# A change to a kernel

A Trainium2 kernel in raw Bass. Each change is traced through the code before it is run; then its result is given, and at the end why.

## The inputs

From the reference program:

~~~python
D_MODEL = 1024
BATCH = 1
SEQ = 512
DEPTH = 1
N_META = 16
EPS = 1e-6
DA_HEADS = 4
DA_HEAD_DIM = 64
DA_V_DIM = 2 * DA_HEAD_DIM
DA_WIDTH = DA_HEADS * DA_V_DIM
ROPE_THETA = 500000.0
ROPE_DIM = DA_HEAD_DIM // 4
Q_BLOCK = 128
GLA_HEADS = 4
GLA_DK = 64
GLA_DV = 128
GLA_WIDTH = GLA_HEADS * GLA_DV
GLA_GATE_RANK = 16
GLA_TAU = 16.0
GLA_CHUNK = 64
MIX_WIDTH = DA_WIDTH + GLA_WIDTH
IN_SIZES = (DA_HEADS * 2 * DA_HEAD_DIM, DA_HEADS * 2 * DA_HEAD_DIM, DA_WIDTH, GLA_HEADS * GLA_DK, GLA_HEADS * GLA_DK, GLA_WIDTH, GLA_WIDTH, GLA_GATE_RANK, GLA_GATE_RANK)
IN_WIDTH = sum(IN_SIZES)
PEER_HEADS = 8
PEER_NKEYS = 128
PEER_EXPERTS = PEER_NKEYS * PEER_NKEYS
PEER_KEY_DIM = 128
PEER_TOPK = 16
PEER_BLOCK = 256
POOL_WINDOWS = (2, 4, 8, 16)
N_POOL_GROUPS = 4
D_POOL = D_MODEL // 2
POOL_GROUP = D_POOL // N_POOL_GROUPS
N_HEADS = 8
D_LAT = D_MODEL // 8
N_IDX_HEADS = 8
D_IDX = 32
INDEX_SCALE = (N_IDX_HEADS ** -0.5) * (D_IDX ** -0.5)
ATTN_SCALE = D_LAT ** -0.5
def setup_inputs(seed=0):
    out = dict(first_inputs(seed))
    for name, value in second_inputs(seed + 1).items():
        if name != "x":
            out[name + "_2"] = value
    return out
def setup_inputs(seed=0):
    import zlib
    import numpy as np
    out = dict(_drawn_inputs(seed))
    spreads = {}
    factors = {'gla_norm_w': 2.697, 'b_gate_2': 8.0, 'kv_norm_g_2': 3.579}
    for name, (base, spread) in spreads.items():
        noise = np.random.default_rng([zlib.crc32(name.encode()), seed]).standard_normal(out[name].shape)
        drawn = base * np.exp(spread * noise) if base else spread * noise
        out[name] = jnp.asarray(drawn.astype(out[name].dtype))
    for name, factor in factors.items():
        out[name] = (out[name] * factor).astype(out[name].dtype)
    return out
~~~

## The kernel

This version passes the check below. Parts that the changes do not touch are left out, as marked.

~~~python
import collections
import itertools
import math
from contextlib import ExitStack
import numpy as np
import concourse.bass as bass
from concourse import mybir
F32 = mybir.dt.float32
F32R = mybir.dt.float32r
BF16 = mybir.dt.bfloat16
U32 = mybir.dt.uint32
ALU = mybir.AluOpType
ACT = mybir.ActivationFunctionType
AX = mybir.AxisListType
P = 128
D = 1024
KD = D // P
T = 512
NT = T // P
META = 16
TM = META + T
HM = TM // 2
BANK = 512
NBANK = 8
SLAB = 2
SLOTS = 4
EPS = 1e-6
NEG = -3.0e38
FILL = -1.0e30
DA_HEADS, DA_DIM, DA_V = 4, 64, 128
# ... lines 31 to 34 left out
GLA_HEADS, GLA_DK, GLA_DV, GLA_TAU, CHUNK, RANK = 4, 64, 128, 16.0, 64, 16
NCHUNK = T // CHUNK
CONSTS = {}
def _const_layout():
    at = 0
    for name, width in (("ident", P), ("causal", P), ("causal_fill", P), ("iota", P), ("sum_f", P + 2),
                        ("sum_b", P + 2), ("sum_m", META), ("keep_f", GLA_HEADS * P), ("keep_b", GLA_HEADS * P),
                        ("cos", (NT + 1) * 8 * HALF), ("sin", (NT + 1) * 8 * HALF)):
# ... lines 43 to 59 left out
    half = np.arange(2)[None, :] * CHUNK
# ... lines 61 to 80 left out
    def __init__(self, eng, sem):
        self.eng, self.sem, self.n = eng, sem, 0
        self.turn, self.per_turn = None, 0
# ... lines 84 to 89 left out
        self.turn, self.per_turn, self.start = turn, per_turn, self.n
# ... lines 91 to 93 left out
        self.turn = None
SEMAPHORES = []
class Scope:
    def __init__(self, nc, ctx, name):
        self.nc, self.ctx, self.name = nc, ctx, name
    def sb(self, name, shape, dt=F32, side="left"):
        return self.ctx.enter_context(self.nc.sbuf_tensor(f"{self.name}_{name}", shape, dt, side=side))
    def sem(self, name):
        sem = self.nc.alloc_semaphore(f"{self.name}_{name}")
        SEMAPHORES.append(sem)
        return sem
# ... lines 105 to 107 left out
    def __init__(self, s, side="left", row=BANK):
        self.raw = s.sb("w_raw", [P, SLOTS, SLAB, BANK], side=side)
        self.hi = s.sb("w_hi", [P, SLOTS, SLAB, row], F32R, side=side)
        self.lo = s.sb("w_lo", [P, SLOTS, SLAB, row], F32R, side=side)
        self.next = 0
        self.landed = [s.sem(f"w_landed{k}") for k in range(SLOTS)]
        self.raw_free = s.sem("w_raw_free")
        self.hi_ready = s.sem("w_hi_ready")
        self.lo_ready = s.sem("w_lo_ready")
        self.slot_free = s.sem("w_slot_free")
# ... lines 118 to 121 left out
    def load(self, sp, n, slot, src, parts=None):
        sp.wait_ge(self.raw_free, n + 1)
        width = src.shape[2]
        sp.dma_start(self.raw[:, slot, :src.shape[1], :width], src).then_inc(self.landed[slot], 16)
    def round_hi(self, act, n, slot, turn, width=BANK, rows=SLAB):
# ... lines 127 to 130 left out
    def take_lo(self, pool, n, slot, width=BANK, rows=SLAB):
# ... lines 132 to 149 left out
def weight_slab(w, s, c0, width=BANK, rows=SLAB):
    return w.rearrange("(k p) n -> p k n", p=P)[:, SLAB * s:SLAB * s + rows, bass.ds(c0, width)]
AHEAD, REST = slice(0, SLOTS - 1), slice(SLOTS - 1, None)
class Gemm:
    def __init__(self, s, ring, bank, name="", banks=NBANK):
        self.ring, self.bank, self.banks = ring, bank, banks
        self.tile_done, self.bank_free = s.sem(name + "tile_done"), s.sem(name + "bank_free")
        self.slab0, self.tile0 = ring.next, 0
    def plan(self, blocks, turns=1):
# ... lines 159 to 166 left out
            b["tile0"] = tile
# ... lines 168 to 175 left out
        self.ring.next = self.slab0
# ... lines 177 to 180 left out
        return self.banks + b["tile0"] + len(b["ms"])
# ... lines 182 to 184 left out
        self.slab0, self.tile0 = at
        self.ring.next = self.slab0
        return found
    def on_sync(self, sp, b, turn=0, part=slice(None)):
# ... lines 189 to 191 left out
    def on_scalar(self, act, b, turn=0, part=slice(None)):
        for i in range(b["slabs"])[part]:
            n = b["slab0"] + i
            self.ring.round_hi(act, n + turn * b["per"][0], n % SLOTS,
                               n // SLOTS + turn * (b["per"][0] // SLOTS), b["width"])
    def on_gpsimd(self, pool, b, turn=0, part=slice(None)):
# ... lines 198 to 200 left out
    def on_tensor(self, pe, b, turn=0, between=None, ready=None):
        ring = self.ring
        for i in range(b["slabs"]):
            n = b["slab0"] + i
            pe.wait_ge(ring.lo_ready, n + 1 + turn * b["per"][0])
            for kk in range(SLAB):
# ... lines 207 to 210 left out
                for j, m in enumerate(b["ms"]):
                    n_tile = b["tile0"] + j
# ... lines 213 to 216 left out
                    wh, wl = ring.hi[:, n % SLOTS, kk, :], ring.lo[:, n % SLOTS, kk, :]
# ... lines 218 to 229 left out
    def take(self, eng, b, use, turn=0):
        for j, m in enumerate(b["ms"]):
            n = b["tile0"] + j
            eng.wait_ge(self.tile_done, n + 1 + turn * b["per"][1])
            use(j, m, self.bank[:, n % self.banks, :]).then_inc(self.bank_free, 1)
class RowStats:
    def __init__(self, s, rows, meta, name="n_", junk=None):
        self.rows, self.meta, self.width = rows, meta, rows.shape[2]
        self.tiles = NT + (meta is not None)
        self.order = list(range(self.tiles))
        self.junk = s.sb(name + "junk", [P, self.width]) if junk is None else junk
        self.ss, self.root = s.sb(name + "ss", [P, NT + 1]), s.sb(name + "root", [P, NT + 1])
        self.rstd = s.sb(name + "rstd", [P, NT + 1])
        self.squared, self.meaned, self.rooted = s.sem(name + "squared"), s.sem(name + "mean"), s.sem(name + "root")
    def tile(self, t):
        return (self.rows[:, t, :], P) if t < NT else (self.meta[:, :], META)
    def on_scalar(self, act, ready):
        for j in range(self.tiles + 1):
            if j < self.tiles:
                t = self.order[j]
                ready(act, t)
                if j:
                    act.wait_ge(self.squared, j)
                src, n = self.tile(t)
                act.activation(self.junk[0:n, :], src, ACT.Square, accum_out=self.ss[0:n, t:t + 1])\
                    .then_inc(self.squared, 1)
            if j:
                t = self.order[j - 1]
                n = self.tile(t)[1]
                act.wait_ge(self.meaned, j)
                act.activation(self.root[0:n, t:t + 1], self.ss[0:n, t:t + 1], ACT.Sqrt).then_inc(self.rooted, 1)
    def on_vector(self, dve, chain, use, front=None):
        for j in range(self.tiles + 1):
            if j < self.tiles:
                t = self.order[j]
                if front:
                    front(t)
                n = self.tile(t)[1]
                dve.wait_ge(self.squared, j + 1)
                dve.tensor_scalar(self.ss[0:n, t:t + 1], self.ss[0:n, t:t + 1], 1.0 / self.width, EPS, ALU.mult,
                                  ALU.add).then_inc(self.meaned, 1)
            if j:
                t = self.order[j - 1]
                n = self.tile(t)[1]
# ... lines 274 to 285 stand in the diff
        self.scaled, self.turned = s.sem("n_scaled"), s.sem("n_turned")
        self.hi_done, self.done = s.sem("n_hi"), s.sem("n_done")
        if meta_first:
            self.stats.order = [NT] + list(range(NT))
            self.meta_turned, self.meta_done = s.sem("n_meta_turned"), s.sem("n_meta_done")
        off = META if meta is not None else 0
        self.cols = slice(off, off + T)
    def on_scalar(self, act, ready, between=None, after_1=None):
        self.stats.on_scalar(act, ready)
        if between:
            between()
        if self.gain_landed is not None:
            act.wait_ge(self.gain_landed, 16)
        for k in range(KD):
            act.wait_ge(self.turned, k + 1)
            act.activation(self.hi[:, k, self.cols], self.bank[:, (k + self.turn) % NBANK, :], ACT.Copy,
                           scale=self.gain[:, k:k + 1]).then_inc(self.hi_done, 1)
            if k == 1 and after_1:
                after_1()
    def on_vector(self, dve, chain, between=None, front=None):
        def scale(t):
            src, n = self.stats.tile(t)
            dve.tensor_scalar(self.xs[0:n, t, :], src, self.stats.rstd[0:n, t:t + 1], None, ALU.mult)\
                .then_inc(self.scaled, 1)
        self.stats.on_vector(dve, chain, scale, front)
        if between:
            between()
        if self.gain_landed is not None:
            dve.wait_ge(self.gain_landed, 16)
        if self.meta_first:
            dve.wait_ge(self.meta_turned, 1)
            self.take_meta(dve, chain, NBANK - 1).then_inc(self.meta_done, 1)
        for k in range(KD):
            dve.wait_ge(self.hi_done, k + 1)
            dve.scalar_tensor_tensor(self.lo[:, k, self.cols], self.bank[:, (k + self.turn) % NBANK, :], self.gain[:, k:k + 1],
                                     self.hi[:, k, self.cols].bitcast(F32), ALU.mult, ALU.subtract)\
                .then_inc(self.done, 1)
        if self.meta is not None and not self.meta_first:
            dve.wait_ge(self.turned, KD + 1)
            self.take_meta(dve, chain, 0).then_inc(self.done, 1)
    def take_meta(self, dve, chain, b):
        src = self.bank[:, b, 0:KD * META].rearrange("p (k m) -> p k m", k=KD)
        gain = self.gain[:, :].unsqueeze(2).to_broadcast([P, KD, META])
# ... lines 329 to 334 left out
    def on_tensor(self, pe):
        def turn_token(t, k):
            last = pe.transpose(self.bank[:, (k + self.turn) % NBANK, t * P:(t + 1) * P],
                                self.xs[:, t, k * P:(k + 1) * P], self.ident)
            if t == NT - 1:
                last.then_inc(self.turned, 1)
        def turn_meta(b):
            for k in range(KD):
                last = pe.transpose(self.bank[:, b, k * META:(k + 1) * META],
                                    self.xs[0:META, NT, k * P:(k + 1) * P], self.ident[0:META, 0:META])
            return last
        if self.meta_first:
            pe.wait_ge(self.scaled, 1)
            turn_meta(NBANK - 1).then_inc(self.meta_turned, 1)
        for t in range(NT):
            pe.wait_ge(self.scaled, t + 1 + self.meta_first)
            for k in range(KD - self.meta_first):
                turn_token(t, k)
        if self.meta_first:
            pe.wait_ge(self.meta_done, 1)
            for t in range(NT):
                turn_token(t, KD - 1)
        elif self.meta is not None:
            pe.wait_ge(self.scaled, NT + 1)
            pe.wait_ge(self.done, 1)
            turn_meta(0).then_inc(self.turned, 1)
def phase_project_1(nc, bank, const, io, life):
    with ExitStack() as ctx:
        s = Scope(nc, ctx, "p1")
        FW, BW = 0, 1
        GK = GLA_HEADS * GLA_DK
        L = life
        tokens_at = -(-nc.sbuf_base // 32) * 32 + 4 * META
        xh, xl = s.sb("xh", [P, KD, TM], F32R), s.sb("xl", [P, KD, TM], F32R)
        gain = s.sb("gain", [P, KD])
        line_up(s, tokens_at)
        ring = WeightRing(s, row=TM)
        gemm = Gemm(s, ring, bank, banks=5)
        SIDE = 5
        w2 = s.sb("w2", [P, 2 * GK])
# ... lines 375 to 385 left out
        S = {n: s.sem(n) for n in names}
        lam_in, lam_prod, lam_sum, lam = (L[n] for n in ("lam_in", "lam_prod", "lam_sum", "lam"))
        ident = const[:, CONSTS["ident"][0]:CONSTS["ident"][1]]
# ... lines 389 to 399 left out
                w2_bias = f.sb("w2_bias", [P, 2 * GK])
# ... lines 401 to 407 left out
        rows96 = slice(96, 96 + 2 * RANK)
        tiles = [(t, P) for t in range(NT)] + [(NT, META)]
# ... lines 410 to 416 left out
        def part(kind, c0, width, meta, dst, dst_meta, f0=0):
            return dict(kind=kind, slab=lambda i, turn: weight_slab(io["w_in"], i, c0, width), width=width,
                        ktiles=KD, x=rows if kind == "rows" else columns, meta=meta, dst=dst, dst_meta=dst_meta,
                        f0=f0)
        zT_b, gq_b, gk_b, gv_b, q_b, k_b, v_b, gr_b = blocks = gemm.plan([
            part("columns", 2976, P, True, L["zT"], None),
            part("columns", 1536, GK, True, L["gqk"], None), part("columns", 1536 + GK, GK, True, L["gqk"], None, 2),
            part("rows", 2048, BANK, True, L["gv"], L["gv_m"]), part("rows", 0, BANK, False, L["q"], None),
            part("rows", 512, BANK, True, L["k"], L["k_m"]), part("rows", 1024, BANK, True, L["v"], L["v_m"]),
            part("rows", 2560, BANK, False, L["gr"], None)])
# ... lines 427 to 456 left out
        def _(pool):
# ... lines 458 to 461 left out
        def _(act):
# ... lines 463 to 502 left out
            act.activation(kmT[:, :], bank[0:META, SIDE + 1, 0:GK], ACT.Copy).then_inc(S["k_taken"], 1)
            act.wait_ge(S["decayed"], 1)
            for i in range(4):
# ... lines 506 to 512 left out
                for n in (2 * i, 2 * i + 1):
                    d, cp, half = chunk_units[n]
# ... lines 515 to 526 left out
            act.wait_ge(gemm.bank_free, gemm.freed(gr_b))
# ... lines 528 to 531 left out
        def _(pe):
            ring.open_slots(pe)
            pe.wait_ge(c_landed, 16)
            norm.on_tensor(pe)
            gemm.on_tensor(pe, zT_b, ready=lambda kt: pe.wait_ge(norm.done, max(kt + 1, 2)))
# ... lines 537 to 549 stand in the diff
            pe.wait_ge(S["y_taken"], NT + 1)
            for g in range(4):
                if g >= 2:
                    pe.wait_ge(S["grown"], g - 1)
                for t in range(NT):
                    lg = y[:, t, g * P:(g + 1) * P]
                    last = pe.matmul(bank[:, SIDE + 1 + g % 2, t * P:(t + 1) * P], lg, sums[g // 2][:, 0:P],
# ... lines 557 to 581 left out
            def within_chunks(t):
# ... lines 583 to 586 left out
                for d in range(2):
                    for hd in range(GLA_HEADS):
                        g, hp = 2 * d + hd // 2, hd % 2
                        r = slice(hp * GLA_DK, (hp + 1) * GLA_DK)
                        cols = slice((2 * d + hd // 2) * P, (2 * d + hd // 2 + 1) * P)
# ... lines 592 to 604 left out
            def chunk_state(n):
                d, cp, half = chunk_units[n]
# ... lines 607 to 626 left out
            def outputs(u):
# ... lines 628 to 634 left out
                for m in range(2):
                    hd = 2 * m + hp
                    r = slice(hp * GLA_DK, (hp + 1) * GLA_DK)
                    cols = slice(m * GLA_DV, (m + 1) * GLA_DV)
# ... lines 639 to 657 left out
        def _(dve):
            chain = Chain(dve, vec)
            gemm.open_banks(dve)
            dve.memset(w2[96:P, :], 0.0).then_inc(S["zeroed"], 1)
            norm.on_vector(dve, chain)
            def take(b):
                def use(j, m, got):
                    if b["kind"] == "rows":
                        return (dve.tensor_copy(b["dst"][:, m, :], got) if m >= 0 else
                                dve.tensor_copy(b["dst_meta"][:, :], got[0:META, :]))
                    f, half = m
                    return dve.tensor_copy(b["dst"][:, b["f0"] + f, half * HM:(half + 1) * HM], got[:, 0:HM])
                gemm.take(dve, b, use)
            def rotate(x, t0, t1, n):
# ... lines 672 to 679 left out
                dve.tensor_tensor(x1, r[0], r[1], ALU.subtract)
                chain(dve.tensor_tensor(x2, r[2], r[3], ALU.add))
            def split(ap):
                return ap.rearrange("p t (h c) -> p t h c", h=8)
            take(zT_b)
            take(gq_b)
# ... lines 686 to 692 stand in the diff
                dve.scalar_tensor_tensor(e[0:n, ts, :], y[0:n, ts, :], -1.0, y[0:n, ts, :], ALU.mult, ALU.max)\
                    .then_inc(S["y_done"], 1)
            take(gk_b)
            for i, (n, ts) in enumerate(groups):
                dve.wait_ge(S["ln_done"], i + 1)
                dve.scalar_tensor_tensor(y[0:n, ts, :], y[0:n, ts, :], 0.0, e[0:n, ts, :], ALU.min, ALU.subtract)\
# ... lines 699 to 701 left out
            dve.wait_ge(gemm.bank_free, gemm.freed(gk_b))
# ... lines 703 to 714 left out
            for g in range(4):
                if g < 2:
                    dve.tensor_tensor(decay[:, g, 0:NCHUNK - 1], ends[:, g, 0:NCHUNK - 1], mid[:, g, 1:NCHUNK], ALU.add)
                    last = dve.tensor_copy(decay[:, g, NCHUNK - 1:NCHUNK], ends[:, g, NCHUNK - 1:NCHUNK])
                else:
                    dve.tensor_tensor(decay[:, g, 1:NCHUNK], ends[:, g, 1:NCHUNK], mid[:, g, 0:NCHUNK - 1], ALU.add)
                    last = dve.tensor_copy(decay[:, g, 0:1], ends[:, g, 0:1])
            last.then_inc(S["decay_sum"], 1)
            dve.tensor_tensor(km[:, :, :], km[:, :, :], L["gqk"][:, 2:4, 0:META], ALU.mult).then_inc(S["km_done"], 1)
# ... lines 724 to 730 stand in the diff
                for d, keep, to in ((FW, c("keep_f"), fw), (BW, c("keep_b"), bw)):
                    last = dve.tensor_tensor(
                        to, bank[:, SIDE + 1:SIDE + 3, d * 2 * P:(d + 1) * 2 * P],
# ... lines 734 to 742 stand in the diff
            take(v_b)
            dve.wait_ge(S["decayed"], 1)
            dve.wait_ge(S["kv_taken"], 9)
            for i in range(NCHUNK - 1):
                f, b = i, NCHUNK - 1 - i
                for m in range(2):
                    last = dve.scalar_tensor_tensor(st[:, m, f + 1, :], st[:, m, f, :], decay[:, m, f:f + 1],
                                                    st[:, m, f + 1, :], ALU.mult, ALU.add)
# ... lines 751 to 755 left out
            dve.sem_inc(S["states"], 1)
# ... lines 757 to 769 left out
            dve.tensor_reduce(lam_sum[:, :], lam_prod[:, :, :], AX.X, ALU.add).then_inc(S["lam_done"], 1)
# ... lines 771 to 777 left out
def phase_diff_attention(nc, bank, const, io, life):
    with ExitStack() as ctx:
# ... lines 780 to 784 left out
        ss, root = s.sb("ss", [P, NT * GLA_HEADS]), s.sb("root", [P, NT * GLA_HEADS])
# ... lines 786 to 791 left out
        squared, mean, rooted = s.sem("squared"), s.sem("mean"), s.sem("rooted")
# ... lines 793 to 797 left out
        ident = const[:, CONSTS["ident"][0]:CONSTS["ident"][1]]
# ... lines 799 to 806 left out
        ring, out_ss = life["ring"], life["out_ss"]
        @block.sync
        def _(sp):
# ... lines 810 to 812 left out
        def _(pool):
# ... lines 814 to 817 left out
        def _(act):
# ... lines 819 to 824 left out
            for r in range(len(turns) + 5):
                if r >= 5:
                    hd, t = turns[r - 5]
                    act.wait_ge(o_taken, r - 4)
                    act.activation(sq[:, 0, :], mix[:, t, hd * DA_V:(hd + 1) * DA_V], ACT.Square,
                                   accum_out=out_ss[:, t * DA_HEADS + hd:t * DA_HEADS + hd + 1]).then_inc(own_squared, 1)
# ... lines 831 to 904 left out
        def _(dve):
# ... lines 906 to 936 left out
            for r in range(len(turns) + 4):
# ... lines 938 to 941 left out
                if 1 <= r <= len(turns):
# ... lines 943 to 950 left out
                    dve.scalar_tensor_tensor(a[:, e % 2, :], p[:, e % 2, 1, :], inv[:, o + 1:o + 2],
                                             a[:, e % 2, :], ALU.mult, ALU.add).then_inc(diffed, 1)
# ... lines 953 to 956 left out
                if r == LINEAR_FROM:
                    dve.wait_ge(rooted, 1)
# ... lines 959 to 961 left out
class TurnColumns:
    def __init__(self, s, source, hi, lo, ident, bank, name="t_"):
        self.source, self.hi, self.lo, self.ident, self.bank = source, hi, lo, ident, bank
        self.turned, self.hi_done, self.done = s.sem(name + "turned"), s.sem(name + "hi"), s.sem(name + "done")
    def on_tensor(self, pe, ks):
        for k in ks:
            for t in range(NT):
                last = pe.transpose(self.bank[:, 4 + k % 4, t * P:(t + 1) * P], self.source(k, t), self.ident)
            last.then_inc(self.turned, 1)
    def on_scalar(self, act, ks):
        for k in ks:
            act.wait_ge(self.turned, k + 1)
            act.activation(self.hi[:, k, :], self.bank[:, 4 + k % 4, :], ACT.Copy).then_inc(self.hi_done, 1)
    def on_vector(self, dve, ks):
        for k in ks:
# ... lines 977 to 984 stand in the diff
    SEMAPHORES.extend(life["ring_sems"])
    with ExitStack() as ctx:
# ... lines 987 to 998 stand in the diff
        ident = const[:, CONSTS["ident"][0]:CONSTS["ident"][1]]
        first, second = range(KD // 2), range(KD // 2, KD)
        HALF_K = KD // 2
        def source(k, t):
            rows, k = (mix_g, k) if k < HALF_K else (mix, k - HALF_K)
            return rows[:, t, k * P:(k + 1) * P]
        turn = TurnColumns(s, source, xh, xl, ident, bank)
        def part(c0):
            return dict(kind="rows", slab=lambda i, _: weight_slab(io["w_out"], first_slab(i), c0),
                        width=BANK, ktiles=KD, x=lambda kt, m: (xh[:, kt, m * P:(m + 1) * P], xl[:, kt, m * P:(m + 1) * P]),
                        meta=False, c0=c0)
        blocks = gemm.plan([part(0), part(BANK)])
        block = s.block()
        @block.sync
        def _(sp):
            sp.dma_start(norm_w[:, :], io["da_subln_w"].to_broadcast([P, DA_V])).then_inc(w_landed, 16)
            for n, b in enumerate(blocks):
                if n:
# ... lines 1017 to 1022 stand in the diff
            gemm.on_gpsimd(pool, blocks[1])
            nc.clear_and_free_semaphores(dead)
        @block.scalar
        def _(act):
            turn.on_scalar(act, first)
            act.wait_ge(mean, 1)
            act.activation(root[:, :], ss[:, :], ACT.Sqrt).then_inc(rooted, 1)
# ... lines 1030 to 1046 stand in the diff
        def _(dve):
            chain = Chain(dve, vec)
            gemm.open_banks(dve)
            dve.tensor_scalar(ss[:, :], ss[:, :], 1.0 / DA_V, EPS, ALU.mult, ALU.add).then_inc(mean, 1)
            turn.on_vector(dve, first)
            dve.wait_ge(w_landed, 16)
            chain(dve.tensor_scalar(norm_w[:, :], norm_w[:, :], 1.0 - LAM_INIT, None, ALU.mult))
            dve.wait_ge(rooted, 1)
            chain(dve.reciprocal(root[:, :], root[:, :]))
            for t in range(NT):
                for hd in range(DA_HEADS):
                    o = mix[:, t, hd * DA_V:(hd + 1) * DA_V]
                    n = t * DA_HEADS + hd
                    last = dve.scalar_tensor_tensor(o, o, root[:, n:n + 1], norm_w[:, :], ALU.mult, ALU.mult)
# ... lines 1061 to 1071 stand in the diff
FETCH, ROW_SLOTS = 8, 8
MACS_FROM, OWN_PART, PACED = 10, 8, 24
# ... lines 1074 to 1086 left out
def place(nc, name, at, shape, dt=F32):
    with ExitStack() as over:
        if at:
            over.enter_context(nc.sbuf_tensor(f"below_{name}", [P, at], F32))
        return over.enter_context(nc.sbuf_tensor(name, shape, dt))
Programs = collections.namedtuple("Programs", "sync gpsimd scalar tensor vector ahead")
def phase_peer(nc, bank, const, io, life):
    with ExitStack() as ctx:
        s = Scope(nc, ctx, "pe")
        h = life["h"]
        K, B = PEER_K, HP // 4
        G = NT * 2
        NB = PEER_KEYS
        G_BANK, A_BANK, S_BANK = 0, 4, 6
        stream = expert_stream()
        N, DOWN = len(stream), len(stream) - NB
# ... lines 1103 to 1107 left out
        hidden = nc.dram_tensor("scratch_hidden", (PEER_KEYS, P, T), F32, kind="Internal").ap()
        ident = const[:, CONSTS["ident"][0]:CONSTS["ident"][1]]
        iota = const[:, CONSTS["iota"][0]:CONSTS["iota"][1]]
        v_rows = place(nc, "pe_v_rows", 0, [P, ROW_SLOTS, D])
        xh, xl = s.sb("xh", [P, KD, T], F32R), s.sb("xl", [P, KD, T], F32R)
        raw = s.sb("raw", [P, RAW, D])
        wh, wl = s.sb("wh", [P, RING, D], F32R), s.sb("wl", [P, RING, D], F32R)
        a_out = s.sb("a_out", [P, 4, T])
        keyT, gateT = s.sb("keyT", [P, 2, P]), s.sb("gateT", [P, P])
        pick = s.sb("pick", [P, NT, 3, P])
        lane, column = s.sb("lane", [P, 1]), s.sb("column", [P, NT - 2])
        expert, cell_f = s.sb("expert", [P, NT - 1, P]), s.sb("cell_f", [P, NT - 1, P])
        row_u, cell_u = s.sb("row_u", [P, P], U32), s.sb("cell_u", [P, NT - 1, P], U32)
        a_own, h_own = s.sb("a_own", [P, PICKS]), s.sb("h_own", [P, PICKS])
        with ExitStack() as first:
            f = Scope(nc, first, "pp")
            gain = f.sb("gain", [P, KD])
# ... lines 1125 to 1131 left out
            spot = f.sb("place", [P, 2, G, K], U32)
            placef = f.sb("placef", [P, 2, G, K])
            hot = f.sb("hot", [P, 2, G, K, K])
# ... lines 1135 to 1141 stand in the diff
            hot1, hot2 = f.sb("hot1", [P, 4, SPREAD, 3, P], BF16), f.sb("hot2", [P, 4, SPREAD, P], BF16)
            gates, gate_16 = f.sb("gates", [P, 3, P]), f.sb("gate_16", [P, P], BF16)
# ... lines 1144 to 1147 left out
        names = ("keys_landed", "w_hi", "w_lo", "item_done", "taken", "scored", "score_taken", "vector_steps",
# ... lines 1149 to 1151 left out
        S = {n: s.sem(n) for n in names}
        a_fetched = [s.sem(f"a_fetched{k}") for k in range(2)]
# ... lines 1154 to 1160 stand in the diff
            k = i - SPREAD_FROM
            return range(PER_STEP * k, PER_STEP * (k + 1)) if 0 <= k < SPREADS // PER_STEP else ()
# ... lines 1163 to 1171 left out
        def on_sync(sp):
            def load(i):
                kind, n = stream[i]
# ... lines 1175 to 1181 stand in the diff
                sp.dma_start(dst, src).then_inc(w_landed[i % RAW], 16)
# ... lines 1183 to 1190 left out
            def load_hidden(n):
# ... lines 1192 to 1204 left out
                    sp.wait_ge(S["h_lo"], n - 3)
# ... lines 1206 to 1213 stand in the diff
                    load(i + RAW)
# ... lines 1215 to 1293 left out
        def on_scalar(act, ahead):
            def split_hi(i):
                act.wait_ge(w_landed[i % RAW], 16 * (i // RAW + 1))
                if i >= RING:
                    act.wait_ge(S["item_done"], i - RING + 1)
                act.activation(wh[:, i % RING, :], raw[:, i % RAW, :], ACT.Copy).then_inc(S["w_hi"], 1)
            def take_item(i):
                kind, n = stream[i]
                act.wait_ge(S["item_done"], i + 1)
                if kind == "query":
                    if n >= 2:
                        act.wait_ge(S["scored"], n - 1)
                    act.activation(qT[:, n % 2, :], bank[:, A_BANK + i % 2, :], ACT.Copy).then_inc(S["taken"], 1)
                else:
                    if n >= 4:
                        act.wait_ge(a_stored[n % 4], 16 * (n // 4))
                    act.activation(a_out[:, n % 4, :], bank[:, A_BANK + i % 2, :], ACT.Gelu).then_inc(S["taken"], 1)
# ... lines 1311 to 1321 left out
            def take_spread(g):
# ... lines 1323 to 1326 left out
                act.activation(slices[:, piece % 2, :, n:n + SPREAD].rearrange("p i n -> p n i"),
                               bank[:, G_BANK + g % 4, :].rearrange("p (n i) -> p n i", n=SPREAD), ACT.Copy)\
                    .then_inc(S["spread_taken"], 1)
            def split_hidden(n):
                act.wait_ge(S["gated"], n + 1)
                if n >= 4:
                    act.wait_ge(S["item_done"], DOWN + n - 3)
# ... lines 1334 to 1340 stand in the diff
                if i < DOWN:
# ... lines 1342 to 1353 left out
        def on_tensor(pe):
            def across(i):
                k, r = i % 2, i % RING
                pe.wait_ge(S["w_lo"], i + 1)
                if i >= 2:
                    pe.wait_ge(S["taken"], i - 1)
                for kt in range(KD):
                    c = slice(kt * P, (kt + 1) * P)
                    if i == 0:
                        pe.wait_ge(norm.done, kt + 1)
# ... lines 1364 to 1391 left out
            def products(n, d):
                i, rows, half = DOWN + n, slice(d // 2 * P, (d // 2 + 1) * P), slice(d % 2 * BANK, (d % 2 + 1) * BANK)
# ... lines 1394 to 1416 left out
        def on_vector(dve, ahead, own, weigh):
            chain = Chain(dve, S["vector_steps"])
            made = itertools.count()
            def split_lo():
# ... lines 1421 to 1527 left out
            def mac(r):
                dve.wait_ge(row_landed[r % ROW_SLOTS], 16 * (r // ROW_SLOTS + 1))
                got, h_r = v_rows[:, r % ROW_SLOTS, :], h_own[:, r:r + 1]
# ... lines 1531 to 1538 stand in the diff
                pick_batch(b)
            at = 7 + 10 * B
            for _ in range(at, TURN):
                split_lo()
            finish(B - 1)
            for _ in range(TURN, SPREAD_FROM):
                split_lo()
# ... lines 1546 to 1574 left out
            for d, b in enumerate(VALUE_BANKS):
                t, half = 1 + d // 2, slice(d % 2 * BANK, (d % 2 + 1) * BANK)
# ... lines 1577 to 1583 left out
POOL_GROUPS, POOL_D = 4, 512
AH, LAT = 8, 128
IDX_H, IDX_D = 8, 32
# ... lines 1587 to 1611 left out
class SecondPlan:
    def __init__(self):
# ... lines 1614 to 1617 left out
        self.banks, self.before = {}, {}
        holder, turn = {}, 0
        for i, (kind, n) in enumerate(items):
            if kind in ROWS:
                half = n // (len([e for e in items if e[0] == kind]) // 2)
# ... lines 1623 to 1647 left out
def phase_second(nc, bank, io, life):
    with ExitStack() as ctx:
# ... lines 1650 to 1653 left out
        def over(name, first, shape, dt=F32):
            return place(nc, f"s2_{name}", HOME + first - B if first >= B else ENDS + first, shape, dt)
        ROW = 576
        X = KD * ROW
        B = 2 * X
        HOME = CONST_W - 64
        ENDS = HOME + 31360
        xh, xl = (over(n, k * X, [P, KD, ROW], F32R)[:, :, ROW - TM:ROW] for k, n in enumerate(("xh", "xl")))
        xs = over("xs", B + 4160, [P, NT + 1, D])
        junk, junk_m = over("junk", B + 9280, [P, D]), over("junk_m", B + 10304, [META, D])
# ... lines 1664 to 1691 left out
        raw = place(nc, "s2_raw", ENDS + B, [P, RAW, D])
        wh, wl = (place(nc, f"s2_w{n}", ENDS + B + (RAW + k * RING) * D, [P, RING, D], F32R)
                  for k, n in enumerate("hl"))
        const, h_in = life["const"], life["h"]
        s.sb("below", [P, CONST_2_W])
        gain, gain_2, b_gate = s.sb("gain", [P, KD]), s.sb("gain_2", [P, KD]), s.sb("b_gate", [P, 3 * KD])
# ... lines 1698 to 1703 left out
        squares = s.sb("squares", [P, 2, NT, 2])
        spread, root, rstd = (s.sb(n, [P, 2, NT]) for n in ("spread", "root", "rstd"))
# ... lines 1706 to 1714 left out
        S = {n: s.sem(n) for n in names}
        w_landed = [s.sem(f"w_landed{k}") for k in range(RAW)]
        taken_by = {"act": S["act_taken"], "dve": S["dve_taken"]}
        ident = const[:, CONSTS["ident"][0]:CONSTS["ident"][1]]
# ... lines 1719 to 1722 left out
        halves = [slice(k * BANK, (k + 1) * BANK) for k in range(2)]
# ... lines 1724 to 1734 left out
        I_BANK, C_BANK, M_BANK = 4, 6, 7
# ... lines 1736 to 1759 left out
            def load(i):
                kind, n = items[i]
                if i >= RAW:
                    sp.wait_ge(S["w_lo"], i - RAW + 1)
                w2 = io["w_in_2"]
                if kind in ROWS:
                    w, per = (io["w_o"], 4) if kind == "wo" else (io["w_down"], KF // 2)
                    src = weight_slab(w, n % per, n // per * BANK)
                elif kind == "index":
                    src = tile_columns(io["w_index"], n * P, P)
                elif kind == "latent":
                    src = tile_columns(io["w_latent"], 0, LAT)
                elif kind == "weigh":
                    src = tile_columns(io["w_latent"], LAT, IDX_H)
                elif kind in PAIRS:
                    src = tile_columns(io["w_a" if kind == "ya" else "w_c"], 2 * n * P, 2 * P)
                elif kind == "yb":
                    src = tile_columns(io["w_b"], n * P, P)
                elif kind in ("silu", "up"):
                    src = tile_columns(io["w_gate_up"], n // 2 * BANK + (kind == "up") * 2 * P + n % 2 * P, P)
                else:
                    first = {"u": 0, "q": 512, "cb": 1960, "cc": 1960 + 512, "cu": 1960 + 1024, "gate": 3496}[kind]
                    src = tile_columns(w2, first + n * P, P)
                k = src.shape[1]
                sp.dma_start(raw[:, i % RAW, 0:width(i)].rearrange("p (k n) -> p k n", k=k), src)\
                    .then_inc(w_landed[i % RAW], 16)
# ... lines 1786 to 1845 left out
        def split_hi(act, i):
            act.wait_ge(w_landed[i % RAW], 16 * (i // RAW + 1))
            if i >= RING:
                act.wait_ge(S["item_done"], i - RING + 1)
            act.activation(wh[:, i % RING, 0:width(i)], raw[:, i % RAW, 0:width(i)], ACT.Copy)\
                .then_inc(S["w_hi"], 1)
# ... lines 1852 to 2405 left out
def program(nc, io):
    SEMAPHORES.clear()
    with ExitStack() as whole:
        bank = whole.enter_context(nc.psum_tensor("bank", [P, NBANK, BANK], F32))
        life = {}
        dead = block_1(nc, bank, io, life)
        experts = life["experts"]
        with nc.Block() as block:
            @block.gpsimd
            def _(pool):
# ... lines 2416 to 2418 left out
            def _(sp):
# ... lines 2420 to 2422 left out
            def _(pool):
# ... lines 2424 to 2426 left out
            def _(act):
# ... lines 2428 to 2430 left out
            def _(pe):
# ... lines 2432 to 2434 left out
            def _(dve):
                experts.vector(dve, *layer.ahead[1:])
                layer.vector(dve)
def block_1(nc, bank, io, life):
# ... lines 2439 to 2442 left out
        life[n] = s.sb(n, [P, NT, BANK])
# ... lines 2444 to 2446 left out
        life[n] = s.sb(n, [META, BANK])
    life["gqk"], life["zT"] = s.sb("gqk", [P, 4, TM]), s.sb("zT", [P, 1, TM])
    spare = life["zT"][:, 0, :]
# ... lines 2450 to 2452 left out
    life["lam_sum"], life["lam"] = (spare[:, BANK + 2 * n:BANK + 2 * n + 2] for n in range(2))
    phase_project_1(nc, bank, const, io, life)
    life["mix"] = Scope(nc, mix_end, "b1m").sb("mix", [P, NT, D // 2], side="right")
# ... lines 2456 to 2472 stand in the diff
    return dead
def layouts(i):
    def rows(a):
# ... lines 2476 to 2478 left out
    w2 = i["w_in_2"][0]
# ... lines 2480 to 2508 left out
def kernel(**inputs):
# ... lines 2510 to 2512 left out
    arrays, io = {}, {}
    for name, a in layouts({n: np.asarray(a) for n, a in inputs.items()}).items():
        a = np.ascontiguousarray(a)
        arrays[f"in_{name}"] = a
        io[name] = nc.dram_tensor(f"in_{name}", a.shape, mybir.dt.from_np(a.dtype), kind="ExternalInput").ap()
    for name, shape in SCRATCH.items():
        io[name] = nc.dram_tensor(f"scratch_{name}", shape, F32, kind="Internal").ap()
    io["out"] = nc.dram_tensor("out", (T, D), F32, kind="ExternalOutput").ap()
# ... lines 2521 to 2523 left out
~~~

## The check

Each version is built for the chip and then run in the instruction-level simulator with its race detector on. The run must end, and the outputs must be finite and agree with the reference within bounds. A version can fail by a data race, a semaphore race, a deadlock, NaN or inf, wrong values, a read of memory that it has not written, or a refusal by the build. The simulator fills memory that was never written with NaN and refuses most reads of bytes that still belong to an earlier tile.

## Change 1, to the kernel above

~~~diff
--- before.py
+++ after.py
@@ -274,12 +274,29 @@
                 dve.wait_ge(self.rooted, j)
                 chain(dve.reciprocal(self.rstd[0:n, t:t + 1], self.root[0:n, t:t + 1]))
                 use(t)
+class SummedStats(RowStats):
+    def __init__(self, s, rows, halves):
+        self.rows, self.meta, self.width, self.halves = rows, None, rows.shape[2], halves
+        self.tiles, self.order = NT, list(range(NT))
+        self.ss, self.root, self.rstd = s.sb("n_ss", [P, NT]), s.sb("n_root", [P, NT]), s.sb("n_rstd", [P, NT])
+        self.meaned, self.rooted = s.sem("n_mean"), s.sem("n_root")
+    def on_scalar(self, act, ready):
+        act.wait_ge(self.meaned, 1)
+        act.activation(self.root[:, :], self.ss[:, :], ACT.Sqrt).then_inc(self.rooted, 1)
+    def on_vector(self, dve, chain, use, front=None):
+        chain(dve.tensor_tensor(self.ss[:, :], self.halves[:, 0, :], self.halves[:, 1, :], ALU.add))
+        dve.tensor_scalar(self.ss[:, :], self.ss[:, :], 1.0 / self.width, EPS, ALU.mult, ALU.add)\
+            .then_inc(self.meaned, 1)
+        dve.wait_ge(self.rooted, 1)
+        chain(dve.reciprocal(self.rstd[:, :], self.root[:, :]))
+        for t in range(NT):
+            use(t)
 class NormColumns:
     def __init__(self, s, rows, meta, gain_col, hi, lo, ident, bank, xs=None, junk=None,
-                 gain_landed=None, turn=0, meta_first=False):
+                 gain_landed=None, turn=0, meta_first=False, halves=None):
         self.turn, self.meta_first = turn, meta_first
         self.gain_landed = gain_landed
-        self.stats = RowStats(s, rows, meta, junk=junk)
+        self.stats = RowStats(s, rows, meta, junk=junk) if halves is None else SummedStats(s, rows, halves)
         self.meta, self.gain, self.hi, self.lo, self.ident, self.bank = meta, gain_col, hi, lo, ident, bank
         self.xs = s.sb("n_xs", [P, self.stats.tiles, D]) if xs is None else xs
         self.mtmp = s.sb("n_mtmp", [P, KD, META]) if meta is not None else None
@@ -537,13 +554,19 @@
             gemm.on_tensor(pe, gq_b)
             pe.wait_ge(S["w2_landed"], 16 * 4)
             pe.wait_ge(gemm.bank_free, gemm.freed(zT_b))
-            for t, n in tiles:
-                if t >= 2:
-                    pe.wait_ge(S["y_taken"], t - 1)
+            def gate_logits(t):
+                n = tiles[t][1]
+                if t >= 3:
+                    pe.wait_ge(S["y_taken"], t - 2)
                 cols = slice(META + t * P, META + (t + 1) * P) if t < NT else slice(0, META)
-                pe.matmul(bank[0:n, SIDE + 1 + t % 2, :], L["zT"][rows96, 0, cols], w2[rows96, :], start=True, stop=True)\
+                pe.matmul(bank[0:n, SIDE + t % 3, :], L["zT"][rows96, 0, cols], w2[rows96, :], start=True, stop=True)\
                     .then_inc(S["z_done"], 1)
-            gemm.on_tensor(pe, gk_b)
+            for t in range(3):
+                gate_logits(t)
+            def logits_after(i):
+                if i < 2:
+                    gate_logits(3 + i)
+            gemm.on_tensor(pe, gk_b, between=logits_after)
             gemm.on_tensor(pe, gv_b)
             pe.wait_ge(c_landed, 32)
             pe.wait_ge(S["lg_done"], 2)
@@ -686,7 +709,7 @@
             dve.wait_ge(S["w2_landed"], 16 * 4)
             for t, n in tiles:
                 dve.wait_ge(S["z_done"], t + 1)
-                dve.tensor_tensor(y[0:n, t, :], bank[0:n, SIDE + 1 + t % 2, :], w2_bias[0:n, :], ALU.add)\
+                dve.tensor_tensor(y[0:n, t, :], bank[0:n, SIDE + t % 3, :], w2_bias[0:n, :], ALU.add)\
                     .then_inc(S["y_taken"], 1)
             dve.wait_ge(S["y_taken"], NT + 1)
             for n, ts in groups:
@@ -724,7 +747,7 @@
             take(q_b)
             dve.wait_ge(gemm.bank_free, gemm.freed(q_b))
             rotate(split(L["q"][:, :, :]), 0, NT, P)
-            for t in range(NT):
+            def mask_chunk(t):
                 dve.wait_ge(S["a_done"], t + 1)
                 fw = at[:, t, :].rearrange("p (b n) -> p b n", b=2)
                 bw = at_b[:, 2 * (t % 2):2 * (t % 2) + 2, :]
@@ -734,9 +757,11 @@
                         keep.rearrange("p (b n) -> p b n", b=2), ALU.mult)
                 last.then_inc(S["a_taken"], 1)
                 dve.wait_ge(S["a_taken"], t + 1)
-                last = dve.tensor_tensor(fw, fw, bw, ALU.add)
-            chain(last)
+                return dve.tensor_tensor(fw, fw, bw, ALU.add)
+            for t in range(NT - 1):
+                mask_chunk(t)
             take(k_b)
+            chain(mask_chunk(NT - 1))
             dve.wait_ge(gemm.bank_free, gemm.freed(k_b))
             rotate(split(L["k"][:, :, :]), 0, NT, P)
             rotate(L["k_m"][:, :].rearrange("p (t h c) -> p t h c", t=1, h=8), NT, NT + 1, META)
@@ -977,8 +1002,11 @@
             dve.wait_ge(self.hi_done, k + 1)
             dve.tensor_tensor(self.lo[:, k, :], self.bank[:, 4 + k % 4, :], self.hi[:, k, :].bitcast(F32), ALU.subtract)\
                 .then_inc(self.done, 1)
+RAW, RING, SPLIT_AHEAD = 4, 3, 2
 PEER_H, PEER_KEYS, PEER_K = 8, 128, 16
 HP = 2 * PEER_H
+def query_slab(io, n):
+    return io["peer_w_q"].rearrange("(k p) n -> p k n", p=P)[:, :, n * P:(n + 1) * P]
 def phase_mix_out(nc, bank, const, io, life):
     dead = list(SEMAPHORES)
     SEMAPHORES.clear()
@@ -987,12 +1015,15 @@
         s = Scope(nc, ctx, "mo")
         mix, mix_g, h = life["mix"], life["mix_g"], life["h"]
         xh, xl = s.sb("xh", [P, KD, T], F32R), s.sb("xl", [P, KD, T], F32R)
-        x_in = s.sb("x_in", [P, NT, D])
-        ring = life["ring"]
+        raw, wh, wl = s.sb("raw", [P, RAW, D]), s.sb("wh", [P, RING, D], F32R), s.sb("wl", [P, RING, D], F32R)
+        x_in, junk = s.sb("x_in", [P, NT, D]), s.sb("junk", [P, BANK])
+        ring, h_ss = life["ring"], life["h_ss"]
         gemm = Gemm(s, ring, bank)
         x_landed = s.sem("x_landed")
         norm_w = s.sb("norm_w", [P, DA_V])
         ss, root = life["out_ss"], s.sb("root", [P, NT * DA_HEADS])
+        query_landed, split, squared = s.sem("query_landed"), s.sem("split"), s.sem("squared")
+        weights_ahead = life["peer_landed"]
         w_landed, mean, rooted, weighed, vec = (
             s.sem("norm_w_landed"), s.sem("mean"), s.sem("rooted"), s.sem("weighed"),
             s.sem("vector_steps"))
@@ -1017,6 +1048,9 @@
                     gemm.on_sync(sp, b)
                 if n == 0:
                     sp.dma_start(x_in[:, :, :], io["x"].rearrange("(t p) d -> p t d", p=P)).then_inc(x_landed, 16)
+            for i in range(RAW):
+                sp.dma_start(raw[:, i, :].rearrange("p (k j) -> p k j", k=KD), query_slab(io, i))\
+                    .then_inc(weights_ahead[i], 16)
         @block.gpsimd
         def _(pool):
             gemm.on_gpsimd(pool, blocks[0], 0, REST)
@@ -1030,17 +1064,27 @@
             turn.on_scalar(act, second)
             gemm.on_scalar(act, blocks[0], 0, REST)
             gemm.on_scalar(act, blocks[1])
+            def squares(half):
+                for m in range(NT):
+                    act.wait_ge(gemm.bank_free, NBANK + blocks[half]["tile0"] + m + 1)
+                    if half or m:
+                        act.wait_ge(squared, half * NT + m)
+                    act.activation(junk[:, :], h[:, m, half * BANK:(half + 1) * BANK], ACT.Square,
+                                   accum_out=h_ss[:, half, m:m + 1]).then_inc(squared, 1)
+            squares(0)
+            for i in range(SPLIT_AHEAD):
+                act.wait_ge(weights_ahead[i], 16)
+                act.activation(wh[:, i, :], raw[:, i, :], ACT.Copy).then_inc(split, 1)
+            squares(1)
         @block.tensor
         def _(pe):
             turn.on_tensor(pe, first)
             def turned(kt):
-                if kt < HALF_K:
-                    pe.wait_ge(turn.done, kt + 1)
+                pe.wait_ge(turn.done, kt + 1)
             def turn_rest(i):
                 if i == 1:
                     pe.wait_ge(weighed, 1)
                     turn.on_tensor(pe, second)
-                    pe.wait_ge(turn.done, KD)
             gemm.on_tensor(pe, blocks[0], between=turn_rest, ready=turned)
             gemm.on_tensor(pe, blocks[1])
         @block.vector
@@ -1061,11 +1105,15 @@
             last.then_inc(weighed, 1)
             turn.on_vector(dve, second)
             dve.wait_ge(x_landed, 16)
-            for b in blocks:
+            def add_rows(b):
                 gemm.take(dve, b, lambda j, m, got: dve.tensor_tensor(
                     h[:, m, b["c0"]:b["c0"] + BANK], got, x_in[:, m, b["c0"]:b["c0"] + BANK], ALU.add))
+            add_rows(blocks[0])
+            for i in range(SPLIT_AHEAD):
+                dve.wait_ge(split, i + 1)
+                dve.tensor_tensor(wl[:, i, :], raw[:, i, :], wh[:, i, :].bitcast(F32), ALU.subtract)
+            add_rows(blocks[1])
 VALUE_BANKS = (0, 1, 2, 3, 6, 7)
-RAW, RING = 4, 3
 GATHERED = P
 DENSE = T - GATHERED
 PICKS = PEER_K * (HP // 2) * GATHERED // P
@@ -1135,7 +1183,8 @@
             tsum = f.sb("tsum", [P, G])
             zeros = f.sb("zeros", [P, SCATTERED])
             gain_landed = s.sem("gain_landed")
-            norm = NormColumns(f, h, None, gain, xh, xl, ident, bank, gain_landed=gain_landed, turn=A_BANK)
+            norm = NormColumns(f, h, None, gain, xh, xl, ident, bank, gain_landed=gain_landed, turn=A_BANK,
+                               halves=life["h_ss"])
         with ExitStack() as second:
             f = Scope(nc, second, "pg")
             slices = f.sb("slices", [P, 2, PEER_KEYS, SLICE_TOKENS])
@@ -1154,7 +1203,7 @@
         added = [s.sem(f"added{t}") for t in range(1, NT - 1)]
         row_landed = [s.sem(f"row_landed{k}") for k in range(ROW_SLOTS)]
         gate_landed = [s.sem(f"gate_landed{k}") for k in range(2)]
-        w_landed = [s.sem(f"w_landed{k}") for k in range(RAW)]
+        w_landed = life["peer_landed"]
         a_stored, a_landed = ([s.sem(f"{n}{k}") for k in range(4)] for n in ("a_stored", "a_landed"))
         slice_stored = [s.sem(f"slice_stored{k}") for k in range(2)]
         def spreads_after(i):
@@ -1175,7 +1224,7 @@
                 if i >= RAW:
                     sp.wait_ge(S["w_lo"], i - RAW + 1)
                 if kind == "query":
-                    src = io["peer_w_q"].rearrange("(k p) n -> p k n", p=P)[:, :, n * P:(n + 1) * P]
+                    src = query_slab(io, n)
                     dst = raw[:, i % RAW, :].rearrange("p (k j) -> p k j", k=KD)
                 else:
                     src, dst = io["peer_u" if kind == "up" else "peer_v"][n, :, :], raw[:, i % RAW, :]
@@ -1206,8 +1255,6 @@
                 sp.wait_ge(a_stored[n % 4], 16 * (n // 4 + 1))
                 sp.dma_start(a_in[:, n % 4, :], hidden[n, :, GATHERED:T]).then_inc(a_landed[n % 4], 16)
             sp.dma_start(gain[:, :], io["ln2_w"]).then_inc(gain_landed, 16)
-            for i in range(RAW):
-                load(i)
             sp.dma_start(keys[:, :, :], io["peer_keys"]).then_inc(S["keys_landed"], 16)
             for i in range(N):
                 if i + RAW < N:
@@ -1334,7 +1381,8 @@
                 else:
                     wait_slices(act)
                 act.activation(hh[:, n % 4, :], a_in[:, n % 4, :], ACT.Copy).then_inc(S["h_hi"], 1)
-            norm.on_scalar(act, lambda e, t: None, lambda: split_hi(0), lambda: split_hi(1))
+            act.sem_inc(S["w_hi"], SPLIT_AHEAD)
+            norm.on_scalar(act, lambda e, t: None)
             for i in range(N):
                 if i + 2 < N:
                     split_hi(i + 2)
@@ -1531,8 +1579,11 @@
                 if r:
                     dve.wait_ge(S["macs"], r)
                 dve.scalar_tensor_tensor(h[:, 0, :], got, h_r, h[:, 0, :], ALU.mult, ALU.add).then_inc(S["macs"], 1)
-            norm.on_vector(dve, chain, split_lo)
-            for _ in range(6):
+            for _ in range(SPLIT_AHEAD):
+                next(made)
+            dve.sem_inc(S["w_lo"], SPLIT_AHEAD)
+            norm.on_vector(dve, chain)
+            for _ in range(7 - SPLIT_AHEAD):
                 split_lo()
             number_lanes()
             for b in range(B):
@@ -2456,17 +2507,23 @@
     made = len(SEMAPHORES)
     ring_scope = Scope(nc, ring_end, "mr")
     life["ring"], life["out_ss"] = WeightRing(ring_scope, side="right"), ring_scope.sb("ss", [P, NT * DA_HEADS], side="right")
+    life["h_ss"] = ring_scope.sb("h_ss", [P, 2, NT], side="right")
     life["ring_sems"] = SEMAPHORES[made:]
     del SEMAPHORES[made:]
     phase_diff_attention(nc, bank, const, io, life)
     parts_end.close()
     s = Scope(nc, rows_end, "b1r")
     life["h"] = s.sb("h", [P, NT, D])
+    made = len(SEMAPHORES)
+    life["peer_landed"] = [s.sem(f"peer_landed{k}") for k in range(RAW)]
+    peer_sems = SEMAPHORES[made:]
+    del SEMAPHORES[made:]
     phase_mix_out(nc, bank, const, io, life)
     ring_end.close()
     mix_end.close()
     gate_end.close()
     dead, life["const"] = list(SEMAPHORES), const
+    SEMAPHORES.extend(peer_sems)
     life["experts"] = phase_peer(nc, bank, const, io, life)
     rows_end.close()
     const_end.close()
~~~

### Trace

1. The hunks in order.
- H1: adds `SummedStats` (`n_ss`, `n_root`, `n_rstd`, semaphores `n_mean`, `n_root`) and the argument `halves` of `NormColumns`.
- H2, H3: gate logits rotate over banks 5, 6, 7; tiles 3 and 4 move inside `gk_b`; `y_taken`, `z_done`.
- H4: `mask_chunk(3)` moves behind `take(k_b)`; `a_done`, `a_taken`, `at`, `at_b`.
- H5: `RAW, RING, SPLIT_AHEAD = 4, 3, 2`; `query_slab`.
- H6: `phase_mix_out` allocates `mo_raw`, `mo_wh`, `mo_wl`, `mo_junk`; semaphores `split`, `squared`, `query_landed`.
- H7: four DMAs into `mo_raw`, incrementing `peer_landed[i]`.
- H8: ScalarE `squares` into `h_ss`, copies into `mo_wh`; PE waits `turn.done` per `kt`.
- H9: VectorE writes `mo_wl` between two `add_rows`.
- H10 to H12: `phase_peer` uses `h_ss`, `peer_landed`, `query_slab`.
- H13: removes the first four `load(i)`.
- H14, H15: `split_hi(0)`, `split_hi(1)` and two `split_lo()` become `sem_inc` by 2.
- H16: allocates `h_ss` in `ring_scope`, keeps `peer_landed` out of `dead`.

2. H2, H3, banks. Tiles 0 to 4 use banks 5, 6, 7, 5, 6. `Gemm(..., banks=5)` keeps to banks 0 to 4. Tile 3 waits `y_taken >= 1`, which the add reading bank 5 raises; tile 4 waits `y_taken >= 2`, the read of bank 6. VectorE waits `z_done >= t + 1` with matmuls in program order, so reuse is ordered.

3. H2, is bank 5 free at tile 0? The norm transposes fill bank 5 for k = 5. `zT_b` waits `norm.done >= max(kt + 1, 2)`, which reaches 8 at kt = 7, provided `ready` is called per kt in lines 207 to 210, which are left out. Other users of bank 5 in this phase are also left out.

4. H2, deadlock? VectorE runs `take(gq_b)`, the five adds, then `take(gk_b)`. `gk_b` has 4 tiles and needs banks that `take(gq_b)` frees, before the adds. `slabs` is 8 / 2 = 4, so `logits_after(0)` and `logits_after(1)` both run, if `between` fires per slab as `turn_rest` with `i == 1` implies. `z_done` reaches 5 without `take(gk_b)`, so no cycle forms. The logits go to banks outside the open accumulation groups, leaving their bits alone.

5. H4. `mask_chunk(3)` waits `a_done >= 4` after `take(k_b)`. A cycle needs PE to wait `a_taken >= 4` before finishing `k_b`; those PE lines (557 to 657) are left out. `at_b` slots 2 and 3 serve t = 1 and t = 3. The add of t = 1 reads them, and `mask_chunk(2)` waits `a_taken >= 3` before t = 3 rewrites them.

6. H8, `squares`. `gemm.take` raises `bank_free` on the add that writes `h[:, m, c0:c0+512]`. The count starts at 8, by `freed`. Block 0 has `tile0` 0: waits 9, 10, 11, 12. Block 1 has `tile0` 4: waits 13 to 16. Each value matches the add of that tile. `junk` is rewritten after `squared >= half * NT + m`: 1, 2, 3, then 4 to 7, always the previous write. VectorE's `split` wait lies after `add_rows(blocks[0])`, which needs nothing from `squares`; ScalarE has issued all its `round_hi` work earlier. No cycle here.

7. H8, PE waits. `turned(kt)` now waits `turn.done >= kt + 1` for kt = 4 to 7, after `turn_rest(1)` issued the second transposes. Block 0 accumulates in banks 0 to 3, the transposes use 4 to 7. Block 1 writes banks 4 to 7 after kt = 7 has waited `done >= 8`, which covers the removed `pe.wait_ge(turn.done, KD)`.

8. H9. `wl[:, i, :]` reads `wh` after `split >= i + 1`; ScalarE raised that after `weights_ahead[i] >= 16`, so `raw` has landed through the chain. Operands are SBUF, all starting at partition 0.

9. H7, H13: who writes `pe_raw` before its first read? The four DMAs write `mo_raw`, allocated by scope "mo" and released when the `ExitStack` of `phase_mix_out` ends. `phase_peer` allocates its own `raw = s.sb("raw", [P, RAW, D])`, named `pe_raw`. With the `load(i)` loop removed, the first load is `load(4)` into slot 0, after `w_lo >= 1`, met at once by the `sem_inc`. `load(5)` fills slot 1 at `w_lo >= 2`. `load(6)` into slot 2 waits `w_lo >= 3`, which needs the split of item 2. At i = 0 ScalarE runs `split_hi(2)`: `w_landed[2] >= 16` is met by the H7 DMA, and it reads `pe_raw[:, 2, :]`. No instruction has written slot 2 under that name.

10. Do the addresses coincide? Both phases allocate `xh`, `xl` (16 KiB each), `raw` (16 KiB), `wh`, `wl` (12 KiB each) in the same order; `place` releases `v_rows` on return. If both scopes start at the same base, which the print, with lines left out, does not settle, the bytes hold the right values. They still belong to `mo_raw`, and the simulator refuses such a read, by an activation, of bytes that belong to an earlier tile. With different bases the read meets foreign or unwritten bytes. Either case is a refused read.

11. H14, H15: `pe_wh`, `pe_wl`. `across(0)` waits `w_lo >= 1`, `norm.done >= kt + 1`, then multiplies from ring slot 0 (lines 1364 to 1391, left out). Slots 0 and 1 were written only as `mo_wh`, `mo_wl`; `split_hi(2)` writes slot 2. The same fault appears on PE. The counts agree: 2 + 5 equals the former 1 + 6, and `w_hi` starts at 2.

12. H1, H16: `h_ss`. It is written in `phase_mix_out` under its own name, but `ring_end.close()` releases it before `phase_peer` reads `halves[:, 0, :]`. The name is unchanged, so the bytes stay its own unless a later tensor writes over them first; no printed line does. The builder accepts a released handle: `place` releases `v_rows` on return, and `mac` reads it in the version that passes; the Trainium skill does not say. No semaphore orders `squares(1)` with the VectorE read; the order rests on the block end. The arithmetic, a sum of two halves over width 1024 plus `EPS`, equals `RowStats`.

13. H16, semaphores. `peer_landed` is removed from `SEMAPHORES` before `phase_mix_out` forms `dead` and added back after the second `dead`, so it keeps 16 into `phase_peer`. `load(4)` raises slot 0 to 32, which `split_hi(4)` awaits as 16 × 2. No wait in `phase_mix_out` covers DMAs 2 and 3; their first waits are in `split_hi(2)` and `split_hi(3)`.

14. Space. `phase_mix_out` grows by 16 + 12 + 12 + 2 = 42 KiB. The ring takes 48 KiB, `xh`, `xl`, `x_in` and `h` 64 KiB, `mix` 8 KiB; with the growth that is 162 KiB of about 208. `const` and `mix_g` are not sized in print, so the total cannot be formed.

15. Weighing. Steps 2 to 8 and 13 close on printed lines, apart from those left out. Step 9 holds on every schedule: `split_hi(2)` reads `pe_raw` slot 2, which only `mo_raw` filled, and step 11 repeats it on PE. A build refusal from space is possible but not shown. The forecast is a refused read of memory that holds another tile's data, early in `phase_peer`.

Verdict before the run: it reads memory that it has not written, or goes out of bounds (chance of passing: 14 in 100).

### Result

The version read memory that it had not written, or went out of bounds.

~~~text
RuntimeError: Attempt to read data for sbuf tensor pe_wh (id: 78) accessed memory that's potentially conflicting with
  - mo_wh (line 100, 
~~~

## Why change 1 failed

Another version passed the same check. Against the failing version:

~~~diff
--- before.py
+++ after.py
@@ -1015,7 +1015,9 @@
         s = Scope(nc, ctx, "mo")
         mix, mix_g, h = life["mix"], life["mix_g"], life["h"]
         xh, xl = s.sb("xh", [P, KD, T], F32R), s.sb("xl", [P, KD, T], F32R)
-        raw, wh, wl = s.sb("raw", [P, RAW, D]), s.sb("wh", [P, RING, D], F32R), s.sb("wl", [P, RING, D], F32R)
+        raw, wh, wl = life["ahead"] = (place(nc, "pe_raw", 0, [P, RAW, D]), place(nc, "pe_wh", RAW * D, [P, RING, D], F32R),
+                                       place(nc, "pe_wl", (RAW + RING) * D, [P, RING, D], F32R))
+        s.sb("ahead", [P, (RAW + 2 * RING) * D])
         x_in, junk = s.sb("x_in", [P, NT, D]), s.sb("junk", [P, BANK])
         ring, h_ss = life["ring"], life["h_ss"]
         gemm = Gemm(s, ring, bank)
@@ -1158,8 +1160,8 @@
         iota = const[:, CONSTS["iota"][0]:CONSTS["iota"][1]]
         v_rows = place(nc, "pe_v_rows", 0, [P, ROW_SLOTS, D])
         xh, xl = s.sb("xh", [P, KD, T], F32R), s.sb("xl", [P, KD, T], F32R)
-        raw = s.sb("raw", [P, RAW, D])
-        wh, wl = s.sb("wh", [P, RING, D], F32R), s.sb("wl", [P, RING, D], F32R)
+        raw, wh, wl = life["ahead"]
+        s.sb("ahead", [P, (RAW + 2 * RING) * D])
         a_out = s.sb("a_out", [P, 4, T])
         keyT, gateT = s.sb("keyT", [P, 2, P]), s.sb("gateT", [P, P])
         pick = s.sb("pick", [P, NT, 3, P])
~~~

`phase_mix_out` fills ring slots 0 and 1 with `act.activation(wh[:, i, :], raw[:, i, :], ACT.Copy)` on `s.sb("wh", ...)` of scope "mo", the tensor `mo_wh`. `phase_peer` then allocates a new tensor `pe_wh`, and `dve.sem_inc(S["w_lo"], SPLIT_AHEAD)` declares items 0 and 1 split. `pe.wait_ge(S["w_lo"], i + 1)` in `across(0)` passes, and slot 0 of `pe_wh` is read though nothing wrote it under that name. The message names the tensors, not the instruction; the reader is likely the first matmul of `across(0)`.

The rule is the simulator's, given under the check, and the message reports a breach of it: bytes that still belong to `mo_wh` may not be read as `pe_wh`. Before the change, `load(i)`, `split_hi(0)` and `split_hi(1)` wrote the peer phase's own tensors first.

Hunk 1 creates the three tensors once with `place`, at offsets 0, 4096 and 7168 elements, and stores them in `life["ahead"]`; hunk 2 reuses those handles. `s.sb("ahead", ...)` reserves the 10240 elements in both phases. Writer and reader become one tensor, so the read is no longer refused: a cure. The reservation in `phase_peer` guards those bytes only if it falls on them, so equal bases still matter there.

The message shows that the two tensors overlap. If they coincide exactly, a chip would read the intended values (not run); the printed lines do not fix both bases.

The trace in hindsight. Step 11 reached the reported pair; steps 9 and 10 gave the rule. Step 15 ranked `split_hi(2)` reading `pe_raw` first, but the message names `pe_wh`: `split_hi(2)` follows all eight copies of `norm.on_scalar`, while `across(0)` starts at `norm.done >= 1`. The repair removes both reads. Step 14 recounts to 42 and 162 KiB. The result bears out step 12 and settles step 14: the build accepted the released `h_ss` and the space. The passing version keeps that `h_ss` read. The message confirms an overlap of the addresses asked about in step 10, not equal bases. Steps 3, 4, 5, 10 and 11 rested on left-out lines.

To carry over. When a load or a hi/lo split is moved into an earlier phase and replaced by a bare `sem_inc`, check that the later phase reads the same tensor handle that was written, not a new allocation of the same shape. List every such first read and order them by their waits.
